# A change to a kernel

A Trainium2 kernel in Tile. Each change is traced through the code before it is run; then its result is given, and at the end why.

## The inputs

From the reference program:

~~~python
D_MODEL = 1024
BATCH = 1
SEQ = 512
DEPTH = 1
N_META = 16
GRID_W = 64
Q_BLOCK = 128
HEAD_DIM = 64
ROPE_THETA = 10000.0
EPS = 1e-6
A_HEADS = 8
A_KV_HEADS = 2
A_GROUP = A_HEADS // A_KV_HEADS
A_WIDTH = A_HEADS * HEAD_DIM
A_KV_WIDTH = A_KV_HEADS * HEAD_DIM
B_HEADS = 4
B_VDIM = 2 * HEAD_DIM
B_WIDTH = B_HEADS * B_VDIM
MIX_WIDTH = A_WIDTH + B_WIDTH
IN_WIDTH = A_WIDTH + 2 * A_KV_WIDTH + 3 * B_WIDTH
D_FF = -(-8 * D_MODEL // (3 * 256)) * 256
MLA_HEADS = 8
MLA_Q_RANK = 384
MLA_KV_RANK = 256
MLA_NOPE_DIM = 64
MLA_ROPE_DIM = 32
MLA_V_DIM = 64
MLA_QK_DIM = MLA_NOPE_DIM + MLA_ROPE_DIM
FOX_HEADS = 8
FOX_HEAD_DIM = 64
FOX_WIDTH = FOX_HEADS * FOX_HEAD_DIM
MIX_WIDTH_2 = MLA_HEADS * MLA_V_DIM + FOX_WIDTH
BLOCK_Q = 128
IN_SPLITS = (MLA_Q_RANK, MLA_KV_RANK, MLA_ROPE_DIM, FOX_WIDTH, FOX_WIDTH, FOX_WIDTH, FOX_HEADS)
IN_WIDTH_2 = sum(IN_SPLITS)
PEER_HEADS = 8
N_KEYS = 128
N_EXPERTS = N_KEYS * N_KEYS
PEER_QDIM = 256
PEER_HALF = PEER_QDIM // 2
def setup_inputs(seed=0):
    out = dict(first_inputs(seed))
    for name, value in second_inputs(seed + 1).items():
        if name != "x":
            out[name + "_2"] = value
    return out
def setup_inputs(seed=0):
    import zlib
    import numpy as np
    out = dict(_drawn_inputs(seed))
    spreads = {}
    factors = {'a_q_norm_g': 8.0,
     'a_k_norm_g': 8.0,
     'b_lambda_k1': 8.0,
     'b_lambda_q2': 8.0,
     'b_ada_2': 7.54,
     'norm1_g_2': 8.0,
     'mla_qa_g_2': 8.0,
     'mla_kva_g_2': 8.0,
     'w_uq_2': 2.899,
     'mla_q_g_2': 8.0,
     'mla_k_g_2': 8.0,
     'fox_q_g_2': 8.0,
     'fox_k_g_2': 8.0,
     'norm2_g_2': 8.0}
    for name, (base, spread) in spreads.items():
        noise = np.random.default_rng([zlib.crc32(name.encode()), seed]).standard_normal(out[name].shape)
        drawn = base * np.exp(spread * noise) if base else spread * noise
        out[name] = __import__('jax').numpy.asarray(drawn.astype(out[name].dtype))
    for name, factor in factors.items():
        out[name] = (out[name] * factor).astype(out[name].dtype)
    return out
~~~

## The kernel

This version passes the check below. Parts that the changes do not touch are left out, as marked.

~~~python
import math
from contextlib import ExitStack
import numpy as np
import concourse.bass as bass
import concourse.tile as tile
from concourse import mybir
F32 = mybir.dt.float32
F32R = mybir.dt.float32r
BF16 = mybir.dt.bfloat16
I32 = mybir.dt.int32
U32 = mybir.dt.uint32
AF = mybir.ActivationFunctionType
# ... lines 13 to 16 left out
P = 128
NTOK = 512
NMETA = 16
NKEY = NTOK + NMETA
HK = NKEY // 2
EPS = 1e-6
NF = 22
FH = NF // 2
NE2 = 128
EARLY = 24
NS = 128
TD = NTOK - NS
NROW = 6
QW = 0.95
# ... lines 31 to 37 stand in the diff
_VECS = ["ga", "gf", "g1", "g2", "bada", "gqa", "gkva", "gsub", "foxq", "foxk", "mlaq", "mlak", "bf"]
_VW = {"ga": 8, "gf": 8, "g1": 8, "g2": 8, "bada": 48, "gqa": 3, "gkva": 2, "gsub": 1, "foxq": 1, "foxk": 1,
       "mlaq": 1, "mlak": 1, "bf": 1}
def _blocks(w, nb):
    k = w.shape[0] // P
    return w.reshape(k, P, nb, P).transpose(2, 1, 0, 3).reshape(nb, P, k * P)
# ... lines 44 to 50 left out
def _arrays(i):
# ... lines 52 to 58 left out
    def heads(w, lo, n):
        return w[:, lo:lo + 64 * n].reshape(w.shape[0], n, 64)[:, :, split].reshape(w.shape[0], 64 * n)
    qa, ka, va = heads(w, 0, 8), heads(w, 512, 2), w[:, 640:768]
    qb, kb, vb = heads(w, 768, 8), heads(w, 1280, 8), w[:, 1792:2304]
    parts = [np.concatenate([ka, va], 1), qa]
    for u in range(2):
        s = slice(256 * u, 256 * u + 256)
        parts += [np.concatenate([kb[:, s], vb[:, s]], 1), qb[:, s]]
# ... lines 67 to 73 stand in the diff
    out["w_dn"] = _chunks(wd)
    wa = f["w_ada_2"].T.reshape(24, 2, P, 1024).transpose(0, 2, 1, 3).reshape(24, P, 2048)
    out["w_ada"] = wa
    w = f["w_in_2"]
    cq, ckv, kpe, fq, fk, fv, fl = np.split(w, np.cumsum([384, 256, 32, 512, 512, 512]), axis=1)
    kf = np.concatenate([kpe, fl, np.zeros((1024, 88), w.dtype)], 1)
    out["w_in2a"] = _chunks(np.concatenate(list(_blocks(np.concatenate([cq, ckv, kf], 1), 6)), 1))
    parts = []
    for u in range(2):
        s = slice(256 * u, 256 * u + 256)
# ... lines 84 to 118 left out
    a = np.concatenate([a, np.zeros((NMETA, 32), np.float32)], 0)
    invb = th ** (-np.arange(0, 64, 2, dtype=np.float32) / np.float32(64))
    b = np.concatenate([np.arange(NMETA, NKEY), np.arange(NMETA)]).astype(np.float32)[:, None] * invb
    pad = np.zeros((5 * P - NKEY, 32), np.float32)
    tab = []
    for x in (a, b):
        for fn in (np.cos, np.sin):
            tab.append(np.concatenate([fn(x), pad], 0).reshape(5, P, 32).transpose(1, 0, 2).reshape(P, 160))
# ... lines 127 to 129 left out
class Stream:
    def __init__(self, nc, raw, ring, depth):
        self.nc, self.raw, self.ring, self.depth = nc, raw, ring, depth
        self.entries, self.pieces = [], []
        self.loaded, self.split, self.freed = 0, 0, 0
# ... lines 135 to 137 left out
    def add(self, ap, widths, act=None, slow=0):
        first = len(self.pieces)
        e = len(self.entries)
        off = 0
        for w in widths:
            self.pieces.append((e, off, w, act, slow > 0 and len(self.pieces) % slow == 0))
            off += w
        self.entries.append((ap, off))
        self.left[e] = len(widths)
        return first
    def widen(self, extra):
        self.extra, self.nraw, self.third = extra, 3, self.loaded % 3
    def reserve(self, e):
        t = self.raw.tile([P, 2048], F32, tag="raw", name="raw")
        self.tiles[e] = t
        self.loaded = e + 1
        return t
    def load(self):
        while self.loaded < len(self.entries):
            e = self.loaded
# ... lines 158 to 160 left out
            if self.extra is not None and e % 3 == self.third:
# ... lines 162 to 164 left out
            self.nc.sync.dma_start(out=t[:, :w], in_=ap)
            self.tiles[e] = t
            self.loaded += 1
    def pump(self, n=99):
        nc = self.nc
        self.load()
# ... lines 171 to 177 stand in the diff
                act(src)
                self.parts[j] = None
            else:
                hi = self.ring.tile([P, 1024], F32R, tag="wh", name="wh")
                lo = self.ring.tile([P, 1024], F32R, tag="wl", name="wl")
                nc.scalar.copy(out=hi[:, :w], in_=src)
                (nc.gpsimd if slow else nc.vector).tensor_tensor(out=lo[:, :w], in0=src, in1=hi[:, :w].bitcast(F32),
                                                                 op=OP.subtract)
                self.parts[j] = (hi, lo)
            self.left[e] -= 1
            self.split += 1
            n -= 1
            self.load()
    def get(self, j):
        while self.split <= j:
            before = self.split
            self.pump(1)
            assert self.split > before, (j, self.split, self.freed)
        return self.parts[j]
    def free(self, j):
        self.freed = max(self.freed, j)
        while self.freed < len(self.pieces) and self.pieces[self.freed][3] is not None and self.freed < self.split:
            self.freed += 1
def _merge(main, filler):
    free = 0.0
    for c in main:
        free += c
        while free > 0:
            f = next(filler, None)
            if f is None:
                break
            free -= f
    for _ in filler:
        pass
def _pipeline(n, stages):
    for i in range(n + max(l for _, l in stages)):
# ... lines 214 to 217 left out
def _run(gen):
    while True:
        try:
            next(gen)
        except StopIteration as e:
            return e.value
class Program:
# ... lines 225 to 227 left out
    def build(self):
        tc, nc = self.tc, self.nc
        with ExitStack() as ctx:
# ... lines 231 to 239 left out
            self.pss = ent(name="pss", bufs=2, space=PSUM)
# ... lines 241 to 253 left out
    def bank(self, shape=(P, 512), name="b"):
        return self.psb.tile(list(shape), F32, tag="b", name=name)
    def bank2(self, name="s2"):
        return self.pss.tile([P, 2, 512], F32, tag="s2", name=name)
    def weave(self, main, slack):
        for i in main:
            self.at_step = i + 1
            self.spare = min(self.spare, 2.0) + slack(i)
            while self.spare > 0 and self.fill():
                pass
    def fill(self):
        us = next(self.filler, -1.0)
        if us < 0:
            return False
        self.spare -= us
        return True
    def since(self, step):
# ... lines 271 to 278 stand in the diff
        mm(out=out, lhsT=a[0], rhs=b[1], start=False, stop=False)
        mm(out=out, lhsT=a[1], rhs=b[0], start=False, stop=stop)
    def rsqrt(self, out, v, n):
        np_ = v.shape[0]
        self.nc.gpsimd.tensor_tensor(out=out, in0=v, in1=self.mhalf[:np_, :n], op=OP.pow)
    def constants(self):
# ... lines 285 to 299 left out
        nv = sum(_VW.values())
        self.vt = cp.tile([P, nv], F32, name="vecs")
        nc.scalar.dma_start(out=self.vt, in_=d["vecs"])
        self.v, o = {}, 0
        for n in _VECS:
            self.v[n] = self.vt[:, o:o + _VW[n]]
            o += _VW[n]
        self.mod = cp.tile([P, 48], F32, name="mod")
# ... lines 308 to 316 stand in the diff
                                 start=j == 0, stop=j == len(acc) - 1)
        v = self.small(n)
        nc.vector.tensor_scalar(out=v, in0=ps[:, :n, 0], scalar1=1.0 / width, scalar2=EPS, op0=OP.mult, op1=OP.add)
        r = self.cp.tile([P, n], F32, name=name)
        self.rsqrt(r, v, n)
        return r
# ... lines 323 to 328 left out
    def spread(self, r, n, ps):
        self.nc.tensor.matmul(out=ps[:, :n * P], lhsT=self.ones, rhs=self.diag(r, n), start=True, stop=True)
    def program(self):
        nc, d = self.nc, self.d
        self.st = st = Stream(nc, self.rawp, self.ringp, 5)
        ch = lambda name: [d[name][i] for i in range(d[name].shape[0])]
        two = [1024, 1024]
        self.pc = pc = {}
        pc["in"] = [st.add(a, two) for a in ch("w_in")][0]
        xts = [self.slot([P, 4, NKEY], name=f"xt{i}") for i in range(2)]
        self.constants()
        first = st.reserve(0)
        for i in range(2):
            s = slice(1024 * i, 1024 * i + 1024)
            nc.sync.dma_start(out=first[:, s], in_=d["w_in"][0][:, s])
# ... lines 344 to 346 left out
        pc["out"] = [st.add(a, two) for a in ch("w_out")][0]
        gu, dn, ada = ch("w_gu"), ch("w_dn"), ch("w_ada")
        pc["gu"], pc["dn"] = {}, {}
        self.n_ada = 0
        na = 0
        for h in range(2):
            for f in range(FH):
                pc["gu"][h * FH + f] = st.add(gu[h * FH + f], two)
# ... lines 355 to 357 left out
            if h == 0:
                first = [st.add(dn[i], two) for i in range(5)]
                first.append(st.add(dn[5][:, 0:1024], [1024]))
                pc["dn"][0] = first[0]
            else:
                first = [st.add(dn[5][:, 1024:2048], [1024])]
                first += [st.add(dn[i], two) for i in range(6, 11)]
                pc["dn"][1] = first[0]
# ... lines 366 to 370 left out
        pc["in2a"] = [st.add(a, two) for a in ch("w_in2a")][0]
        pc["in2f"] = [st.add(a, two) for a in ch("w_in2f")][0]
        pc["mla"] = [st.add(a, [576, 512]) for a in ch("w_mla")]
        pc["o"] = [st.add(a, two) for a in ch("w_o")][0]
        pc["pq"] = [st.add(a, two, slow=2) for a in ch("w_pq")][0]
        pu, pv = ch("pu"), ch("pv")
        pc["u"], pc["w"] = {}, {}
        for g in range(EARLY):
            pc["u"][g] = st.add(pu[g], two, slow=1)
        early, late = list(range(EARLY)), list(range(EARLY, 64))
        self.order = []
        while early or late:
            n = 2 if early else 4
            self.order += early[:2] + late[:n]
            early, late = early[2:], late[n:]
        for i, g in enumerate(self.order):
            n = self.order[i + 1] if i < 63 else 0
            if n >= EARLY:
                pc["u"][n] = st.add(pu[n], two, slow=3)
            pc["w"][g] = st.add(pv[g], two, slow=3)
# ... lines 391 to 408 left out
    def block1(self, xts):
        nc, st, d = self.nc, self.st, self.d
        ga = self.v["ga"]
        self.ah = [self.slot([P, 4, NKEY], F32R, name="ah") for _ in range(2)]
        self.al = [self.slot([P, 4, NKEY], F32R, name="al") for _ in range(2)]
# ... lines 414 to 417 left out
        xrow = [self.pt([P, 1024], name="xrow") for _ in range(5)]
        for i in range(5):
            n = P if i < 4 else NMETA
            nc.sync.dma_start(out=xrow[i][:n], in_=d["xrows"][i * P:i * P + n, :])
        for i in range(2):
            st.pump(1)
            for k in range(4 * i, 4 * i + 4):
                x = xts[i][:, k % 4, :]
                h, l = self.ah[i][:, k % 4, :], self.al[i][:, k % 4, :]
# ... lines 427 to 434 left out
        for i in range(5):
            n = P if i < 4 else NMETA
# ... lines 437 to 441 left out
        for n, c in ((P, slice(0, 4)), (NMETA, slice(4, 5))):
# ... lines 443 to 447 left out
        A, B = {"nh": 8, "dv": 64}, [{"nh": 4, "dv": 128} for _ in range(2)]
        self.late = []
        self.mixed = {}
        self.at_step, self.spare = 0, 0.0
        def constants():
            self.tab = self.rotary_tables(*loads1, self.pt)
            self.lam(lv)
        def filler():
            yield from self.proj1(A, 0, {4: constants})
# ... lines 457 to 471 stand in the diff
            pass
        self.ah = [self.slot([P, 4, NTOK], F32R, name="ah") for _ in range(2)]
        self.al = [self.slot([P, 4, NTOK], F32R, name="al") for _ in range(2)]
# ... lines 475 to 481 stand in the diff
            for j in range(2):
                self.mixed[k + 2 * i + j] = t[:, 0, j], t[:, 1, j]
    def lam(self, lv):
        nc = self.nc
        pr = self.tmp([P, 2, 64], name="lpr")
# ... lines 487 to 506 left out
    def rotary_tables(self, tr, gn, new):
        nc = self.nc
        tab = new([P, 2, 2, 4, 64], name="tab")
        meta = self.ph.tile([NMETA, 1, 2, 1, 64], F32, tag="tabm", bufs=2, name="tabm")
        for n, t, tiles, qks in ((P, tab, slice(0, 4), range(2)), (NMETA, meta, slice(4, 5), range(1, 2))):
# ... lines 512 to 525 left out
    def rotate(self, out, src, tc_, ts, n, nh, half):
        nc = self.nc
        w = 2 * half
        m1 = self.tmp([P, nh, w], name="m1")
        m2 = self.tmp([P, nh, w], name="m2")
        lead = list(src.shape[:-1])
        b = lambda t, lo, k: (t[:n, lo:lo + k].unsqueeze(1) if len(lead) == 2 else
                              t[:n, lo:lo + k].unsqueeze(1).unsqueeze(1)).to_broadcast(lead + [k])
        v = (lambda t: t[:n]) if len(lead) == 2 else (lambda t: t[:n].rearrange("p (a d) f -> p a d f", d=lead[2]))
        cut = (lambda t, lo, hi: t[:, :, lo:hi]) if len(lead) == 2 else (lambda t, lo, hi: t[:, :, :, lo:hi])
        nc.vector.tensor_tensor(out=v(m1), in0=src, in1=b(tc_, 0, w), op=OP.mult)
# ... lines 537 to 543 stand in the diff
            s = slice((k % per) * width, (k % per) * width + width)
            a = (self.ah[k // 4][:, k % 4, tok:tok + n], self.al[k // 4][:, k % 4, tok:tok + n])
# ... lines 546 to 552 stand in the diff
        nc = self.nc
        sq = self.tmp([P, nh, w], name="hsq")
        nc.scalar.activation(out=sq[:n], in_=src, func=AF.Square)
        return sq
    def head_rstd(self, sq, n, nh, by):
        nc = self.nc
# ... lines 559 to 566 left out
    def transposed(self, blocks, n, dst, tok, scale=None, rows=P):
        nc = self.nc
        nb = len(blocks)
        ps = self.bank((P, nb, P), name="tps")
        for j, s in enumerate(blocks):
            nc.tensor.transpose(out=ps[:rows, j, :n], in_=s, identity=self.ident[:n, :n])
        self.evac(dst[0][:rows, :, tok:tok + n], dst[1][:rows, :, tok:tok + n], ps[:rows, :, :n], scale)
    def evac(self, hi, lo, ps, scale=None):
        nc = self.nc
        if scale is None:
            nc.scalar.copy(out=hi, in_=ps)
            nc.vector.tensor_tensor(out=lo, in0=ps, in1=hi.bitcast(F32), op=OP.subtract)
        else:
            nc.scalar.activation(out=hi, in_=ps, func=AF.Copy, scale=scale)
            nc.vector.scalar_tensor_tensor(out=lo, in0=ps, scalar=scale, in1=hi.bitcast(F32),
                                           op0=OP.mult, op1=OP.subtract)
    def proj1(self, U, unit, then={}):
        nc, st = self.nc, self.st
        first = self.pc["in"] + (0, 6, 12)[unit]
        qfirst = first + (2 if unit == 0 else 4)
        nk = 2 if unit == 0 else 4
        dv = 128 if unit == 0 else 256
        kw = 64 * nk
        width = kw + dv
        per = 1024 // width
# ... lines 592 to 594 left out
        if unit == 0:
# ... lines 596 to 598 left out
        U["vm"] = self.ph.tile([NMETA, 256], F32, tag="vm", bufs=2, name="vm")
# ... lines 600 to 602 left out
        if unit == 0:
            U["q"] = tuple(self.slot([P, 4, NTOK], F32R, name="qt") for _ in range(2))
# ... lines 605 to 607 left out
        def keys(i, ps):
            n = P if i < 4 else NMETA
            ks = ps[:n, 0:kw].rearrange("p (h f) -> p h f", h=nk)
            ss = self.head_sq(ks, n, nk, 64)
            kr = self.tmp([P, 4, 64], name="kr")
            src = ks.unsqueeze(2).to_broadcast([n, 2, 2, 64]) if unit == 0 else ks
# ... lines 614 to 619 left out
            def scaled():
                f = self.small(4)
                if unit == 0:
# ... lines 623 to 641 left out
            def turned():
                self.transposed(self.pairs(qr, P, nb), P, U["q"], i * P)
                U["ready"] = i + 1
            return scaled, turned
        qw = 64 * nq
        for i in range(9):
# ... lines 648 to 660 stand in the diff
            if unit > 0 or i > 1:
                st.pump(2)
    def lagged(self):
        at = {}
        if len(self.late) > 0:
            at[4] = self.late[-1][0]
# ... lines 667 to 678 stand in the diff
        q = tuple(a[r, hb, t * P:t * P + P] for a in U["q"])
        for c in range(2):
            k = tuple(a[r, kb, c * HK:c * HK + HK] for a in U["k"])
            self.mm3(s[:, c, :HK], q, k, True, True)
        return s
    def neg_max(self, s, axis):
# ... lines 685 to 687 left out
    def turn1(self, p, pt, pm, s2):
        nc = self.nc
        ps = self.bank((P, 4, P), name="tp")
        m = s2[0:NMETA, 0, HK:HK + P]
# ... lines 692 to 695 left out
        nc.scalar.copy(out=pt, in_=ps)
    def turn_back(self, os, k, t, scale=None):
        ps = self.bank((P, P), name="ot")
        self.nc.tensor.transpose(out=ps, in_=os, identity=self.ident)
        hi, lo = self.mixed[k]
        self.evac(hi[:, t * P:t * P + P], lo[:, t * P:t * P + P], ps, scale)
    def attend1(self, A, B):
# ... lines 703 to 706 left out
        at = [{} for _ in todo]
        s2 = []
        def scores(i):
# ... lines 710 to 712 left out
            for hb, row, kb in ([(h // 2, 64 * (h % 2), h // 4)] if u is None else [(h, 0, h), (h, 64, h)]):
                s = self.scores1(U, hb, row, kb, t)
                s2.append(s)
                at[i]["s"].append((s[:, :, :HK], self.neg_max(s[:, :, :HK], AX.XY)))
        def exps(i):
            U, t, h, u = todo[i]
            e = at[i]
            e["sum"] = at[i - 1]["sum"] if u is None and h % 2 else self.small(2)
            e["p"] = []
            for j, (s, nb) in enumerate(e.pop("s")):
                p = self.tmp([P, NKEY], name="prob")
                c = h % 2 if u is None else j
                nc.scalar.activation(out=p.rearrange("p (a b) -> p a b", a=2), in_=s, func=AF.Exp, bias=nb,
                                     accum_out=e["sum"][:, c:c + 1])
                e["p"].append(p)
        def combine(i):
            if todo[i][3] is None:
# ... lines 730 to 733 left out
            nc.vector.reciprocal(out=r, in_=e["sum"])
            nc.vector.tensor_scalar(out=c, in0=r[:, 1:2], scalar1=e["sum"][:, 0:1], scalar2=self.nlam,
# ... lines 736 to 738 left out
        def turn(i, own, older):
            if (todo[i][3] is None) != own:
# ... lines 741 to 744 left out
            e["pm"] = self.ph.tile([NMETA, P], F32, tag="pm", bufs=3, name="pm")
            self.turn1(e.pop("p")[0], e["pt"][:, k], e["pm"], s2[older])
        def values(i):
# ... lines 748 to 750 left out
            if u is None:
                e["o"] = at[i - 1]["o"] if k else self.bank((P, 2, 64), name="o")
                o, c = e["o"][:, k], slice(64 * (h // 4), 64 * (h // 4) + 64)
            else:
                o, c = self.bank((P, P), name="o"), slice(128 * h, 128 * h + 128)
# ... lines 756 to 758 left out
            if u is None and k == 0:
                return
            e["os"] = os = self.ph.tile([P, P], F32, tag="os", bufs=4, name="os")
            if u is None:
                r = self.small(2)
                nc.vector.reciprocal(out=r, in_=e["sum"])
                nc.vector.tensor_tensor(out=os.rearrange("p (a b) -> p a b", a=2), in0=e.pop("o"),
# ... lines 766 to 770 left out
        def norm(i):
            if todo[i][3] is None:
# ... lines 773 to 778 left out
        def normed(i):
            if todo[i][3] is None:
# ... lines 781 to 783 left out
        def back(i):
            U, t, h, u = todo[i]
            if u is None:
                if h % 2:
                    if h // 2 not in self.mixed:
                        self.mix_tiles(0, 2)
                    self.turn_back(at[i].pop("os"), h // 2, t)
            else:
                k = 4 + 2 * u + h
                if k not in self.mixed:
                    self.mix_tiles(4 + 2 * u)
                self.turn_back(at[i].pop("os"), k, t, self.gsub)
        yield from _pipeline(len(todo), [(lambda i: turn(i, False, -1), 2), (scores, 0), (lambda i: turn(i, True, -2), 2),
                                         (exps, 0), (combine, 1), (values, 4), (norm, 5), (normed, 6), (back, LAST1)])
# ... lines 798 to 809 stand in the diff
                st.pump(2)
            self.add_x(dblk, ps, gate)
            if done:
                done(dblk)
    def add_x(self, k, ps, gate):
        nc, x = self.nc, self.x(k)
        if gate is None:
# ... lines 817 to 819 left out
    def split_x(self, k, g):
        nc = self.nc
        h, l = self.ah[k // 4][:, k % 4, :], self.al[k // 4][:, k % 4, :]
# ... lines 823 to 825 left out
    def square(self, k):
# ... lines 827 to 829 left out
        if k == 0:
            self.acc = [sq]
        elif k == 7:
            self.acc.append(sq)
        else:
            nc.gpsimd.tensor_tensor(out=self.acc[0], in0=self.acc[0], in1=sq, op=OP.add)
    def modulated(self, g, shift, scale, name):
# ... lines 837 to 839 left out
        r = self.rstd_cols(self.acc, 4, 1024, name + "r")
        rb = self.bank(name="rb")
        self.spread(r, 4, rb)
        self.ah = [self.slot([P, 4, NTOK], F32R, name="ah") for _ in range(2)]
        self.al = [self.slot([P, 4, NTOK], F32R, name="al") for _ in range(2)]
        for k in range(8):
            t = self.tmp([P, NTOK], name="ht")
            nc.vector.scalar_tensor_tensor(out=t, in0=self.x(k), scalar=gs[:, k:k + 1], in1=rb,
                                           op0=OP.mult, op1=OP.mult)
            h, l = self.ah[k // 4][:, k % 4, :], self.al[k // 4][:, k % 4, :]
# ... lines 850 to 868 left out
    def ffn(self):
        nc, st, pc = self.nc, self.st, self.pc
        rb = self.pt([P, NTOK], name="rbf")
        for half in range(2):
            th = [self.slot([P, 4, NTOK], F32R, name="th") for _ in range(2)]
            tl = [self.slot([P, 4, NTOK], F32R, name="tl") for _ in range(2)]
            eh = [self.pt([P, 2, NTOK], F32R, name="eh") for _ in range(2)]
# ... lines 876 to 899 stand in the diff
                nc.scalar.activation(out=s_, in_=a, func=AF.Silu)
                t = self.tmp([P, NTOK], name="su")
                nc.vector.tensor_tensor(out=t, in0=pss[1], in1=s_, op=OP.mult)
                h, l = part(th, eh, f), part(tl, el, f)
# ... lines 904 to 909 stand in the diff
            for dblk in range(8):
                ps = self.bank(name="dn")
                for f in range(FH):
                    hi, lo = st.get(pc["dn"][half] + b // 8)
                    s = slice((b % 8) * P, (b % 8) * P + P)
                    self.mm3(ps, (hi[:, s], lo[:, s]), (part(th, eh, f), part(tl, el, f)), f == 0, f == FH - 1)
                    b += 1
                    if b % 8 == 0:
                        st.free(pc["dn"][half] + b // 8)
                        st.pump(2)
                t = self.tmp([P, NTOK], name="dr")
                nc.vector.tensor_tensor(out=t, in0=ps, in1=rb, op=OP.mult)
                (nc.gpsimd if dblk < 6 else nc.vector).tensor_tensor(out=self.x(dblk), in0=self.x(dblk), in1=t, op=OP.add)
                if half == 1:
                    self.square(dblk)
        st.pump()
    def block2(self):
        nc, st, d = self.nc, self.st, self.d
# ... lines 928 to 933 left out
        U = [{} for _ in range(6)]
        self.mixed = {}
        self.late = []
        self.at_step, self.spare = 0, 0.0
        t = [self.pt([P, 2, NTOK], F32R, name="mix") for _ in range(2)]
        for k in range(2):
            self.mixed[4 + k] = t[0][:, k], t[1][:, k]
        gate = mod[:, 16:24]
        def filler():
            for u in range(2):
                yield from self.proj_fox(U[u], u)
# ... lines 945 to 951 stand in the diff
            st.pump()
            yield from self.out_part(self.pc["o"], range(4, 8), gate)
            yield from self.since(48 + LAST2)
            yield from self.out_part(self.pc["o"] + 4, range(0, 2), gate)
        self.filler = filler()
        self.weave(self.attend2(U), lambda i: 2.0 if i < 16 else 1.4)
        for _ in self.filler:
            pass
        _run(self.out_part(self.pc["o"] + 6, range(2, 4), gate, self.square))
# ... lines 961 to 1007 left out
    def compressed(self):
        nc, st = self.nc, self.st
        first = self.pc["in2a"]
# ... lines 1011 to 1015 left out
        def done(b, ps):
            if b < 5:
                acc, j = (aq, b) if b < 3 else (ak, b - 3)
                dst = self.cq if b < 3 else self.ckv
                g = (self.v["gqa"] if b < 3 else self.v["gkva"])[:, j:j + 1]
                if j == 0:
                    nc.scalar.activation(out=acc, in_=ps, func=AF.Square)
                else:
                    sq = self.tmp([P, NTOK], name="csq")
                    nc.scalar.activation(out=sq, in_=ps, func=AF.Square)
                    nc.gpsimd.tensor_tensor(out=acc, in0=acc, in1=sq, op=OP.add)
# ... lines 1027 to 1029 left out
        for grp in ((0, 1, 2), (3, 4, 5)):
            pss = [self.bank(name="c2") for _ in grp]
            for k in range(8):
                s = slice(k * P, k * P + P)
                for b, ps in zip(grp, pss):
                    hi, lo = st.get(first + b)
                    self.mm3(ps, (hi[:, s], lo[:, s]),
                             (self.ah[k // 4][:, k % 4, :], self.al[k // 4][:, k % 4, :]), k == 0, k == 7)
            st.free(first + grp[-1] + 1)
            st.pump(3)
            for b, ps in zip(grp, pss):
                done(b, ps)
        self.rq = self.rstd_cols([aq], 4, 384, "rq")
        self.rkv = self.rstd_cols([ak], 4, 256, "rkv")
# ... lines 1044 to 1048 left out
        ps = self.bank((P, 4, 40), name="kpt")
# ... lines 1050 to 1054 left out
        nc.scalar.copy(out=kcf, in_=ps)
# ... lines 1056 to 1067 left out
    def forget(self, z):
# ... lines 1069 to 1086 left out
        ps = self.bank(name="fc")[0:8]
# ... lines 1088 to 1098 left out
        for side in range(2):
# ... lines 1100 to 1105 left out
            self.frow.append(t)
    def proj_fox(self, U, unit):
        nc, st = self.nc, self.st
        first = self.pc["in2f"] + 6 * unit
        kt = self.slot([P, 2, 2, NTOK], F32R, name="kt")
        U["k"] = (kt[:, 0], kt[:, 1])
        U["v"] = self.pt([P, 4, 256], name="vt")
        qt = self.slot([P, 2, 2, NTOK], F32R, name="qt")
        U["q"] = (qt[:, 0], qt[:, 1])
        for i in range(8):
            ps = self.bank(name="pj")
# ... lines 1117 to 1129 stand in the diff
            if i < 4:
                nc.scalar.copy(out=U["v"][:, t, :], in_=ps[:, 256:512])
            u = self.head_rstd(sq, P, 4, 1.0 / 64)
            def scaled(n=n, u=u, by=1.0 if i < 4 else 0.125):
                if by != 1.0:
                    nc.vector.tensor_scalar(out=u, in0=u, scalar1=by, scalar2=None, op0=OP.mult)
# ... lines 1136 to 1140 left out
            self.late.append((scaled, turned))
            st.pump(2)
    def proj_mla(self, U, unit):
        nc, st = self.nc, self.st
        first = self.pc["mla"][unit]
        qt, kt = self.slot([P, 2, 2, NTOK], F32R, name="qt"), self.slot([P, 2, 2, NTOK], F32R, name="kt")
        U["q"], U["k"] = (qt[:, 0], qt[:, 1]), (kt[:, 0], kt[:, 1])
        if unit % 2 == 0:
            self.vm = self.pt([P, 2, 4, 128], name="vt")
        U["v"] = self.vm[:, unit % 2]
        qh, ql = st.get(first)
        kh, kl = st.get(first + 1)
        for i in range(4):
            tk = slice(i * P, i * P + P)
            pj = self.bank(name="pj")
            ps, pk = pj[:, 0:192], pj[:, 192:448]
            at = self.lagged()
            for k in range(3):
                s = slice(192 * k, 192 * k + 192)
                self.mm3(ps, (self.cq[0][:, k, tk], self.cq[1][:, k, tk]), (qh[:, s], ql[:, s]), k == 0, k == 2)
# ... lines 1161 to 1163 left out
            for k in range(2):
                s = slice(256 * k, 256 * k + 256)
                self.mm3(pk, (self.ckv[0][:, k, tk], self.ckv[1][:, k, tk]), (kh[:, s], kl[:, s]), k == 0, k == 1)
            if i == 3:
                st.free(first + 2)
# ... lines 1169 to 1175 left out
            qs, ks = qk[:, 0], qk[:, 1]
            nc.scalar.copy(out=qs[:, :, 0:64], in_=q[:, :, 0:64])
            nc.scalar.copy(out=ks[:, :, 0:64], in_=kx)
# ... lines 1179 to 1188 left out
            def scaled(i=i, qs=qs, ks=ks, u=u):
# ... lines 1190 to 1195 left out
                nc.vector.tensor_tensor(out=ks[:, :, 0:64], in0=ks[:, :, 0:64],
                                        in1=f[:, 2:4].unsqueeze(2).to_broadcast([P, 2, 64]), op=OP.mult)
                nc.vector.tensor_tensor(out=ks[:, :, 64:96], in0=self.kpr[:, i].unsqueeze(1).to_broadcast([P, 2, 32]),
                                        in1=u[:, 2:4].unsqueeze(2).to_broadcast([P, 2, 32]), op=OP.mult)
            def turned(i=i, qs=qs, ks=ks):
                self.transposed([qs[:, j, :] for j in range(2)], P, U["q"], i * P, rows=96)
                self.transposed([ks[:, j, :] for j in range(2)], P, U["k"], i * P, self.gmla[0:96], rows=96)
                U["ready"] = i + 1
            self.late.append((scaled, turned))
            st.pump(2)
            yield 0.65
    def attend2(self, units):
# ... lines 1208 to 1210 left out
        at = [{} for _ in todo]
        def scores(i):
# ... lines 1213 to 1216 left out
            at[i]["two"] = at[i - 1]["two"] if k else self.bank2()
            s = at[i]["two"][:, k, :n]
            if u < 2:
                r, blk = slice(64 * k, 64 * k + 64), h // 2
            else:
                r, blk = slice(0, 96), h
# ... lines 1223 to 1233 left out
        def exps(i):
            u, t, h = todo[i]
            e, k = at[i], h % 2
            s, nb = e.pop("s")
            n = (t + 1) * P
            e["sum"] = at[i - 1]["sum"] if k else self.small(2)
            e["p"] = self.tmp([P, n], name="prob")
            nc.scalar.activation(out=e["p"], in_=s, func=AF.Exp, bias=nb, accum_out=e["sum"][:, k:k + 1])
        def turn(i):
# ... lines 1243 to 1245 left out
            p = e.pop("p")
            ps = self.bank((P, 4, P), name="tp")
            for j in range(t + 1):
                nc.tensor.transpose(out=ps[:, j, :], in_=p[:, j * P:j * P + P], identity=self.ident)
            nc.scalar.copy(out=e["pt"][:, k, 0:t + 1, :], in_=ps[:, 0:t + 1, :])
        def values(i):
            u, t, h = todo[i]
            e, k = at[i], h % 2
            e["o"] = at[i - 1]["o"] if k else self.bank((P, 2, 64), name="ov")
# ... lines 1255 to 1257 left out
            if k:
                r = self.small(2)
                nc.vector.reciprocal(out=r, in_=e["sum"])
# ... lines 1261 to 1270 left out
        yield from _pipeline(len(todo), [(turn, 3), (scores, 0), (exps, 0), (values, 5), (back, LAST2)])
    def peer(self):
        nc, st, d, pc = self.nc, self.st, self.d, self.pc
# ... lines 1274 to 1291 left out
        for j in range(16):
            if j == 0:
                pss = [self.bank(name="qp") for _ in range(2)]
                for k in range(8):
                    s = slice(k * P, k * P + P)
                    for b in range(2):
                        hi, lo = st.get(pc["pq"] + b)
                        self.mm3(pss[b], (hi[:, s], lo[:, s]),
                                 (self.ah[k // 4][:, k % 4, :], self.al[k // 4][:, k % 4, :]), k == 0, k == 7)
            elif j >= 2:
                pss.append(self.bank(name="qp"))
                _run(self.fixed(pss[j], pc["pq"] + j, NTOK))
            st.free(pc["pq"] + j + 1)
            qp = self.tmp([P, NTOK], name="qp")
            nc.scalar.copy(out=qp, in_=pss[j])
# ... lines 1307 to 1311 left out
            st.pump(2)
        last = (15, prev)
# ... lines 1314 to 1316 left out
        self.gates_of, self.acts_of, self.loaded = {}, {}, -1
        _merge(self.gates(val, idx, last, keys), early)
        self.yres = [self.bank2(name="yres") for _ in range(2)]
        self.yres = [t[:, i, 0:TD] for t in self.yres for i in range(2)]
        self.yres += [self.bank(name="yres")[:, 0:TD] for _ in range(2)]
        self.yacc = [self.tmp([P, TD], name="yacc") for _ in range(2)]
        st.widen(lambda: self.slot([P, 2048], name="raw3"))
        w, todo = self.weights(0, self.acts_of.pop(0))
# ... lines 1325 to 1327 left out
        for i in range(64):
            self.ahead(i + 1)
# ... lines 1330 to 1334 left out
            if i < 63:
                g = self.order[i + 1]
                if g >= EARLY:
                    nxt = self.weights(i + 1, _run(self.u_phase(g, self.tick)))
                    nxt[1][0]()
                elif nxt is None:
                    nxt = self.weights(i + 1, self.acts_of.pop(i + 1))
# ... lines 1342 to 1344 left out
            at = dict(zip((3, 5), todo[1:]))
            if i == 63:
                for _ in self.rows:
                    pass
                yt = [self.bank((P, 4, P), name="yt") for _ in range(2)]
# ... lines 1350 to 1352 left out
                for k in range(8):
                    self.finish(k, slice(0, NS), yt[k // 4][:, k % 4, 0:NS])
            if i < 62 and self.order[i + 2] < EARLY:
                def at_end():
                    nonlocal nxt
                    nxt = self.weights(i + 2, self.acts_of.pop(i + 2))
# ... lines 1359 to 1366 left out
    def natural(self, i):
        nc = self.nc
        t = self.tmp([P, 4, P], name="hf")
        nc.vector.tensor_tensor(out=t, in0=self.ah[i][:, :, 0:P].bitcast(F32),
                                in1=self.al[i][:, :, 0:P].bitcast(F32), op=OP.add)
        ps = self.bank((P, 4, P), name="hn")
        for k in range(4):
            nc.tensor.transpose(out=ps[:, k, :], in_=t[:, k, :], identity=self.ident)
        nc.scalar.copy(out=self.hn[:, i * 512:i * 512 + 512].rearrange("p (a b) -> p a b", a=4), in_=ps)
    def halves(self, j, qp, keys, val, idx):
        nc = self.nc
        ps = self.bank((P, 4, P), name="sc")
# ... lines 1379 to 1381 left out
        nc.scalar.copy(out=sc, in_=ps)
        for t in (0, 2):
            self.best([(sc[:, i, :], val[:, i, j], idx[:, i, j]) for i in (t, t + 1)])
    def best(self, rows):
        nc = self.nc
        rest = [self.ph.tile([P, P], F32, tag="rest", bufs=4, name="rest")[:, 0:a.shape[-1]] for a, _, _ in rows]
# ... lines 1388 to 1391 left out
        for (a, v, ix), b in zip(rows, rest):
            nc.vector.match_replace(out=b, in_to_replace=v[:, 0:8], in_values=a, imm_value=-3e38)
        for (a, v, ix), b in zip(rows, rest):
            nc.vector.max(out=v[:, 8:16], in_=b)
        for (a, v, ix), b in zip(rows, rest):
            nc.vector.max_index(out=ix[:, 8:16], in_max=v[:, 8:16], in_values=b)
    def early_u(self):
        nc = self.nc
        for g in range(EARLY):
            ga = yield from self.u_phase(g)
            nc.scalar.dma_start(out=self.sd[g], in_=ga)
    def fixed(self, ps, j, n=TD):
        hi, lo = self.st.get(j)
        for k in range(8):
            s = slice(k * P, k * P + P)
            self.mm3(ps[:, 0:n], (hi[:, s], lo[:, s]),
                     (self.ah[k // 4][:, k % 4, NTOK - n:], self.al[k // 4][:, k % 4, NTOK - n:]), k == 0, k == 7)
            yield 0.48
    def u_phase(self, g, tick=None):
        nc, st = self.nc, self.st
        ga = self.pt([P, 2 * TD], name="ga")
        for e in range(2):
            j = self.pc["u"][g] + e
            ps = self.bank(name="ua")
            yield from self.fixed(ps, j)
            nc.scalar.activation(out=ga[:, e * TD:e * TD + TD], in_=ps[:, 0:TD], func=AF.Gelu_apprx_tanh)
            st.free(j + 1)
            st.pump(2)
# ... lines 1420 to 1422 left out
    def gates(self, val, idx, last, keys):
        nc = self.nc
        self.halves(last[0], last[1], keys, val, idx)
# ... lines 1426 to 1432 left out
        for t in range(4):
            yield from self.best_sums(val, top, topc, t)
            if t == 0:
# ... lines 1436 to 1439 left out
                yield from self.experts(sel[:, 0], ixf[:, 0], ee)
# ... lines 1441 to 1446 left out
                if NS < P:
                    yield from self.dense_gates(0, ee, gt[:, 0], NS // 32)
# ... lines 1449 to 1453 left out
        yield from self.experts(sel[:, 1], ixf[:, 1], ee)
# ... lines 1455 to 1466 left out
        self.ahead(0)
    def dense_gates(self, t, ee, gt, first):
        nc = self.nc
        ps = self.bank((P, 3, P), name="et")
# ... lines 1471 to 1474 left out
        nc.scalar.copy(out=et[:, 0:3], in_=ps)
        nc.scalar.mul(out=et[:, 3], in_=ps[:, 2], mul=-1.0)
        todo = [(blk, q) for blk in range(first, 4) for q in range(8)]
# ... lines 1478 to 1495 left out
        for n, (blk, q) in enumerate(todo):
            if q == 0:
                stage = [self.slot([P, 64, 32], name="stage") for _ in range(2)]
            if n + 1 < len(todo):
                ones(n + 1)
            o1, o2 = hot.pop(n)
            pg = self.bank((P, 4, P), name="pg")
            for i in range(4):
                nc.tensor.matmul(out=pg[:, i, :], lhsT=o1[:, i, :], rhs=o2[:, i, :], start=True, stop=True)
            for e in range(2):
                nc.scalar.copy(out=stage[e][:, :, q * 4:q * 4 + 4].rearrange("p e t -> p t e"),
# ... lines 1507 to 1569 left out
    def sparse(self):
        nc = self.nc
        buf = [self.slot([P, 2, 1024], name="rows") for _ in range(NROW // 2)]
# ... lines 1573 to 1607 left out
    def ahead(self, i):
        nc = self.nc
        for k in (i, i + 1, i + 2):
            if k >= 64 or k <= self.loaded:
                continue
            self.loaded = k
# ... lines 1614 to 1623 left out
    def weights(self, i, ga):
# ... lines 1625 to 1629 left out
        def gated():
            for e in range(2):
                a = ga[:, e * TD:e * TD + TD].rearrange("p (b t) -> p b t", b=TD // 32)
                nc.gpsimd.tensor_tensor(out=a, in0=a, in1=gt[:, :, 2 * (g % 2) + e, :], op=OP.mult)
        return (wh, wl), (gated, lambda: nc.scalar.copy(out=wh, in_=ga),
                          lambda: nc.vector.tensor_tensor(out=wl, in0=ga, in1=wh.bitcast(F32), op=OP.subtract))
    def v_phase(self, i, w, at):
        nc, st = self.nc, self.st
        j = self.pc["w"][self.order[i]]
        vv = [st.get(j), st.get(j + 1)]
        for n, k in enumerate((0, 1, 6, 2, 3, 7, 4, 5)):
            if n in at:
                at[n]()
            s = slice(k * P, k * P + P)
# ... lines 1644 to 1646 left out
            else:
                o = self.bank(name="yv")[:, 0:TD]
                f = l = True
            for e in range(2):
                c = slice(e * TD, e * TD + TD)
                self.mm3(o, (vv[e][0][:, s], vv[e][1][:, s]), (w[0][:, c], w[1][:, c]), f and e == 0, l and e == 1)
# ... lines 1653 to 1658 left out
            if n in (3, 5):
                st.pump(2)
            if i == 63:
                self.finish(k, slice(NS, NTOK), y if k >= 6 else o)
                nc.sync.dma_start(out=self.out[k * P:(k + 1) * P, :], in_=self.x(k))
            self.tick(0.96 * ROWS)
        st.free(j + 2)
        st.pump(2)
def kernel(**inputs):
    import concourse.bacc as _bacc
    from concourse.bass_utils import run_bass_kernel_spmd as _run_spmd
# ... lines 1670 to 1680 left out
~~~

## The check

Each version is built for the chip and then run in the instruction-level simulator with its race detector on. The run must end, and the outputs must be finite and agree with the reference within bounds. A version can fail by a data race, a semaphore race, a deadlock, NaN or inf, wrong values, a read of memory that it has not written, or a refusal by the build. The simulator fills memory that was never written with NaN and refuses most reads of bytes that still belong to an earlier tile. Tile gives a tile its slot at its first write; tiles of one tag take their slots in the order in which the code first writes them, while other ready work may be reordered; a deadlock over slots is found when the kernel is built.

## Change 1, to the kernel above

~~~diff
--- before.py
+++ after.py
@@ -31,7 +31,7 @@
 QR = 0.4
 ROWS = 0.28
 LAST1 = 7
-SL1 = (2.0, 5.0, 3.0, 1.5)
+SL1 = (2.1, 5.0, 1.5, 1.0)
 LAST2 = 8
 NEG = -1e30
 MAGIC = 12582912.0
@@ -67,7 +67,7 @@
     out["w_in"] = _chunks(np.concatenate([_rows(p) for p in parts], 1))
     wo = f["w_out"][0]
     out["w_out"] = np.concatenate([_chunks(np.concatenate(list(_blocks(w, 8)), 1))
-                                   for w in (wo[:512], wo[512:768], wo[768:])])
+                                   for w in (wo[:512], wo[512:])])
     wg, wu = _blocks(f["w_gate"][0], NF), _blocks(f["w_up"][0], NF)
     out["w_gu"] = np.concatenate([wg, wu], 2)
     wd = f["w_down"][0].reshape(2, FH, P, 8, P).transpose(2, 0, 3, 1, 4).reshape(P, 2 * 8 * FH * P)
@@ -171,7 +171,7 @@
         while n > 0 and self.split < len(self.pieces):
             j = self.split
             e, off, w, act, slow = self.pieces[j]
-            if j - self.freed >= self.depth or e >= self.loaded:
+            if sum(p[3] is None for p in self.pieces[self.freed:j]) >= self.depth or e >= self.loaded:
                 break
             src = self.tiles[e][:, off:off + w]
             if act is not None:
@@ -271,8 +271,10 @@
         while self.at_step < step:
             yield -1.0
     def require(self, U, t):
+        spare = self.spare
         while U.get("ready", 0) <= t:
             assert self.fill(), "the filler waits for what waits for it"
+        self.spare = max(self.spare, min(spare, 0.0))
     def mm3(self, out, a, b, start, stop):
         mm = self.nc.tensor.matmul
         mm(out=out, lhsT=a[0], rhs=b[0], start=start, stop=False)
@@ -308,9 +310,9 @@
     def row(self, lo, n):
         a = self.d["rows"][0:1, lo:lo + n]
         return bass.AP(tensor=a.tensor, offset=a.offset, ap=[[0, P], [1, n]])
-    def rstd_cols(self, acc, n, width, name):
-        nc = self.nc
-        ps = self.bank((P, 4, 96), name="ssb")
+    def rstd_cols(self, acc, n, width, name, ps=None):
+        nc = self.nc
+        ps = self.bank((P, 4, 96), name="ssb") if ps is None else ps[:, 0, 0:384].rearrange("p (a b) -> p a b", a=4)
         for i in range(n):
             for j, a in enumerate(acc):
                 nc.tensor.matmul(out=ps[:, i, :], lhsT=a[:, i * P:(i + 1) * P], rhs=self.ones[:, 0:96],
@@ -457,15 +459,13 @@
             yield from self.proj1(B[0], 1)
             yield from self.since(30)
             yield from self.proj1(B[1], 2)
-            yield from self.flush()
             st.pump()
             self.xr = [self.slot([P, 4, NTOK], name=f"xr{i}") for i in range(2)]
             for i in range(2):
                 nc.gpsimd.dma_start(out=self.xr[i],
                                     in_=d["xt"][i].rearrange("p (k t) -> p k t", k=4)[:, :, 0:NTOK])
+            yield from self.since(32 + LAST1)
             yield from self.out_part(self.pc["out"], range(0, 4))
-            yield from self.since(40 + LAST1)
-            yield from self.out_part(self.pc["out"] + 4, range(4, 6))
         self.filler = filler()
         self.weave(self.attend1(A, B), lambda i: SL1[0] if i < 32 else SL1[1] if i < 40 else SL1[2] if i < 48 else SL1[3])
         for _ in self.filler:
@@ -475,7 +475,7 @@
         def done(k):
             self.split_x(k, self.v["gf"])
             self.square(k)
-        _run(self.out_part(self.pc["out"] + 6, range(6, 8), done=done))
+        _run(self.out_part(self.pc["out"] + 4, range(4, 8), done=done))
     def mix_tiles(self, k, n=1):
         for i in range(n):
             t = self.slot([P, 2, 2, NTOK], F32R, name="mix")
@@ -537,7 +537,7 @@
         nc.vector.tensor_tensor(out=cut(v(m2), 0, half), in0=cut(src, half, w), in1=b(ts, 0, half), op=OP.mult)
         nc.vector.tensor_tensor(out=cut(v(m2), half, w), in0=cut(src, 0, half), in1=b(ts, half, half), op=OP.mult)
         nc.gpsimd.tensor_tensor(out=out, in0=m1[:n], in1=m2[:n], op=OP.add)
-    def products(self, ps, tok, n, first, width, per, at=None, ahead=False):
+    def products(self, ps, tok, n, first, width, per, at=None, last=False):
         st = self.st
         for k in range(8):
             hi, lo = st.get(first + k // per)
@@ -546,7 +546,8 @@
             self.mm3(ps[:n, :width], a, (hi[:, s], lo[:, s]), k == 0, k == 7)
             if at and k in at:
                 at[k]()
-            if k % 2 and ahead:
+            if last and (k + 1) % per == 0:
+                st.free(first + k // per + 1)
                 st.pump(1)
             yield 3 * max(width, 256) / 2400
     def head_sq(self, src, n, nh, w):
@@ -648,13 +649,9 @@
             ps = self.bank(name="pj")
             at = self.lagged()
             if i < 5:
-                yield from self.products(ps, i * P, P if i < 4 else NMETA, first, width, per, at, unit > 0 and i == 0)
+                yield from self.products(ps, i * P, P if i < 4 else NMETA, first, width, per, at, i == 4)
             else:
-                yield from self.products(ps, (i - 5) * P, P, qfirst, qw, 1024 // qw, at)
-            if i == 4:
-                st.free(first + width // 128)
-            if i == 8:
-                st.free(qfirst + qw // 128)
+                yield from self.products(ps, (i - 5) * P, P, qfirst, qw, 1024 // qw, at, i == 8)
             self.late.append(keys(i, ps) if i < 5 else queries(i - 5, ps))
             if i in then:
                 then[i]()
@@ -667,12 +664,6 @@
         if len(self.late) > 1:
             at[2] = self.late[-2][1]
         return at
-    def flush(self):
-        late, self.late = self.late, []
-        late[-1][0]()
-        late[-2][1]()
-        yield 1.0
-        late[-1][1]()
     def scores1(self, U, hb, row, kb, t):
         s = self.bank2()
         r = slice(row, row + 64)
@@ -798,12 +789,18 @@
     def out_part(self, first, ks, gate=None, done=None):
         st = self.st
         per = 1024 // (len(ks) * P)
+        at = {}
+        if self.late:
+            at = dict(zip((0, 2, 6), (self.late[-1][0], self.late[-2][1], self.late[-1][1])))
+            self.late = []
         for dblk in range(8):
             hi, lo = st.get(first + dblk // per)
             ps = self.bank(name="po")
             for n, k in enumerate(ks):
                 o = (dblk % per * len(ks) + n) * P
                 self.mm3(ps, (hi[:, o:o + P], lo[:, o:o + P]), self.mixed[k], n == 0, n == len(ks) - 1)
+                if at:
+                    at.pop(dblk * len(ks) + n, lambda: None)()
                 yield 0.65
             if dblk % per == per - 1:
                 st.free(first + dblk // per + 1)
@@ -876,24 +873,12 @@
             el = [self.pt([P, 2, NTOK], F32R, name="el") for _ in range(2)]
             def part(a, e, f):
                 return a[f // 4][:, f % 4] if f < 8 else e[(f - 8) // 2][:, (f - 8) % 2]
-            for f in range(FH):
-                j = pc["gu"][half * FH + f]
-                pss = []
-                for which in range(2):
-                    hi, lo = st.get(j + which)
-                    ps = self.bank(name="gu")
-                    for k in range(8):
-                        s = slice(k * P, k * P + P)
-                        self.mm3(ps, (hi[:, s], lo[:, s]),
-                                 (self.ah[k // 4][:, k % 4, :], self.al[k // 4][:, k % 4, :]), k == 0, k == 7)
-                    st.free(j + which + 1)
-                    pss.append(ps)
-                    st.pump(2)
-                if half == 0 and f == 0:
-                    r = self.rstd_cols(self.acc, 4, 1024, "rf")
-                    rb_ps = self.bank(name="rb")
-                    self.spread(r, 4, rb_ps)
-                    nc.scalar.copy(out=rb, in_=rb_ps)
+            def products(ps, j, k):
+                hi, lo = st.get(j)
+                s = slice(k * P, k * P + P)
+                self.mm3(ps, (hi[:, s], lo[:, s]), (self.ah[k // 4][:, k % 4, :], self.al[k // 4][:, k % 4, :]),
+                         k == 0, k == 7)
+            def gated(f, pss):
                 a = self.tmp([P, NTOK], name="gr")
                 nc.vector.tensor_tensor(out=a, in0=pss[0], in1=rb, op=OP.mult)
                 s_ = self.tmp([P, NTOK], name="sl")
@@ -904,6 +889,33 @@
                 nc.scalar.copy(out=h, in_=t)
                 nc.vector.tensor_tensor(out=l, in0=t, in1=h.bitcast(F32), op=OP.subtract)
                 st.pump(2)
+            for f in range(FH):
+                j = pc["gu"][half * FH + f]
+                if half == 0 and f == 0:
+                    four = [(self.bank(name="gu"), pc["gu"][i // 2] + i % 2) for i in range(4)]
+                    for k in range(8):
+                        for ps, i in four:
+                            products(ps, i, k)
+                    pss = [ps for ps, _ in four[0:2]]
+                    r = self.rstd_cols(self.acc, 4, 1024, "rf", self.bank2())
+                    st.free(j + 2)
+                    st.pump(2)
+                    rb_ps = self.bank2()[:, 0]
+                    self.spread(r, 4, rb_ps)
+                    nc.scalar.copy(out=rb, in_=rb_ps)
+                elif half == 0 and f == 1:
+                    pss = [ps for ps, _ in four[2:4]]
+                    st.free(j + 2)
+                else:
+                    pss = []
+                    for which in range(2):
+                        ps = self.bank(name="gu")
+                        for k in range(8):
+                            products(ps, j + which, k)
+                        st.free(j + which + 1)
+                        pss.append(ps)
+                        st.pump(2)
+                gated(f, pss)
                 if half == 0 and f == 2:
                     self.trig2()
             b = 0
@@ -945,7 +957,6 @@
             for u in range(4):
                 yield from self.since((16, 16, 37, 40)[u])
                 yield from self.proj_mla(U[2 + u], u)
-            yield from self.flush()
             self.xr = [self.slot([P, 4, NTOK], name=f"xr{i}") for i in range(2)]
             for k in range(8):
                 nc.gpsimd.dma_start(out=self.x(k), in_=xd[k])
@@ -1117,13 +1128,9 @@
             at = self.lagged()
             t = i % 4
             if i < 4:
-                yield from self.products(ps, t * P, P, first, 512, 2, at)
+                yield from self.products(ps, t * P, P, first, 512, 2, at, i == 3)
             else:
-                yield from self.products(ps, t * P, P, first + 4, 256, 4, at)
-            if i == 3:
-                st.free(first + 4)
-            if i == 7:
-                st.free(first + 6)
+                yield from self.products(ps, t * P, P, first + 4, 256, 4, at, i == 7)
             sq = self.head_sq(ps[:, 0:256].rearrange("p (h f) -> p h f", h=4), P, 4, 64)
             n = self.tmp([P, 4, 64], name="fn")
             nc.scalar.copy(out=n.rearrange("p h f -> p (h f)"), in_=ps[:, 0:256])
~~~

### Trace

1. Inventory, in diff order.
 - `SL1`: filler pacing only.
 - `w_out`: host layout becomes two groups of 512 rows.
 - `pump`: the depth test counts only pieces without `act`.
 - `require`: restores `spare` after forced fills.
 - `rstd_cols`: optional PSUM argument.
 - block1 filler: `flush` dropped, `since(32 + LAST1)` added before `out_part(range(0, 4))`, middle part dropped. Last call is now `+4, range(4, 8)`.
 - `products`: `last` frees each piece and pumps. `proj1` and `proj_fox` lose their own frees.
 - `flush` removed. `out_part` runs the late closures.
 - `ffn`: the first two `f` share a k loop over four `b` banks, with norm work on tag `s2`.
 - block2: `flush` dropped.

2. `w_out` layout. `_blocks(w, 8)` for 512 rows gives 8 blocks of [128, 512], so 4096 columns. `st.add(a, two)` implies 2048-wide chunks, so that is 2 chunks and 4 pieces. Two groups give 4 chunks and 8 pieces, the old total (4+2+2). In `out_part(pc["out"] + 4, range(4, 8))`, `per` = 1024/512 = 2, so dblk 7 reads piece +7 at `o = (1*4+n)*128`, at most 896. The block for row group n of output block dblk sits there. `wo[512:]` rows match `mixed[4..7]`. Indices agree.

3. Does a freed piece still have a reader? In `products`, unit 0 keys have width 256, `per` 4: at i == 4, k=3 frees first+1 and k=7 frees first+2. The removed line freed first + 256//128 = first+2. Units 1 and 2: width 512, `per` 2, frees first+1 to first+4. Queries of unit 0: `qw` 512, frees up to qfirst+4. Queries of later units: 256, `per` 4, up to qfirst+2. Fox: first+4, then first+4+2 = first+6. Each free follows the last `mm3` on that piece in the last token trip, so no later `get` names it. The removed `ahead` pumping only prefetched, and `get` pumps on demand. Every use is ahead of the free point.

4. Ring depth. A piece with `act` sets `self.parts[j] = None` and takes no `wh` or `wl` tile, so counting only `p[3] is None` still limits unfreed ring tiles to 5, as before. Four pieces must be held at once in `ffn`: gu0 (2) and gu1 (2), perhaps with `act` pieces between them. The ring count before the fourth is 3, below 5, so `get`'s assert holds on this condition. `e >= self.loaded` is served by `load` as raw tiles empty in order. The load gate is in left-out lines and unchanged.

5. Can the filler stall on its own condition? B1's final `ready` is now set inside `out_part`, after `since(39)`. `attend1` handles A in 0..31, B0 in 32..39 and B1 in 40..47, as the old `since(40 + LAST1)` and the slack ranges show. When main runs step 40, `weave` has set `at_step` to 40, so `since(39)` has passed and `fill` returns True until `ready` is 4. B0's last closures run in B1's first `products`, behind `since(30)` and before step 36 first needs one of them. Unit 5 in block2 is needed at step 56, and nothing gates that `out_part` beyond `since(40)`. No assert fires.

6. Are all the closures run, in the right order? After trip 8, `late[-1][0]`, `late[-2][1]` and `late[-1][1]` are outstanding, since `lagged` runs the scaled one at k=4 and the older turned one at k=2. `out_part` places exactly these at counts 0, 2 and 6, reached at dblk 0 n=0, dblk 0 n=2 and dblk 1 n=2. `at.pop(..., lambda: None)` is a no-op elsewhere. `self.late = []` prevents repeats in the other `out_part` calls. The order is the removed `flush`'s.

7. `mixed` readers. `out_part(range(0, 4))` needs A's last `back` at step 31+7=38; `at_step` ≥ 39 means step 38 is emitted. For block2's `range(4, 8)`, fox ends at item 31 and its back is at step 39, covered by `since(40)` of the last MLA unit. The final `range(4, 8)` of block1 runs after `weave` ends. `done(dblk)` follows `add_x`, and both partial sums have reached `x(dblk)` by then. Nothing reads early.

8. Held tiles. `require` now forgives debt, so the filler runs earlier and may sit at `since(30)` or `since(39)` with closures outstanding. Could the `kr`/query temporaries starve main? At most the same two or three tiles are held as in steady `lagged` flow, and slots come from a free pool, so the hold is not rotated against. `yacc` already holds `tmp` tiles through a long phase. B1's query and key tiles were first written by earlier turned closures, so moving the last ones past `xr` adds no new slot claim. `xr` can use the slots of the old `ah`/`al`, whose readers, B1's products, are already emitted. Pool sizes are in left-out lines, and earlier B1 work overlapping A's tail leaves some uncertainty.

9. PSUM in `ffn`. `pss` has bufs=2 with two banks each, 4 of 8 banks; the size of `psb` is left out, and 4 banks remain. `four` takes four `b` tiles at once. Would a fifth be needed before release? `rstd_cols` gets `self.bank2()`, and `rb_ps` is `self.bank2()[:, 0]`, both tag `s2`. The four are read by `gated(0)` and `gated(1)`, and the next `gu` bank at f=2 comes after both. Earlier `po` banks are consumed by `add_x`. Four suffice if `psb` owns the rest, as `yres` plus working banks later suggest.

10. Shapes and accumulation there. `ps[:, 0, 0:384]` rearranged with a=4 gives [128, 4, 96], matching `ps[:, i, :]` and the `ones[:, 0:96]` rhs. The spread writes 512 fp32, one bank. The Trainium skill's PSUM page says an opening matmul clears written bits over its own bank; the four interleaved groups are in four separate tiles, each padded to a bank, so none clears another's. `nc.scalar.copy` writes `rb` before `gated(0)` reads it.

11. Remaining `ffn` order. At f=0, `st.free(j + 2)` follows all products. At f=1, `four[2:4]` maps to pc["gu"][1] and +1, gate then up, as `gated` expects in `pss[0]` and `pss[1]`. `trig2` still runs after f=2. In `out_part`, the turned transposes take their own bank beside the open `po`, the same pairing as with `pj` before.

12. Weighing. No index, ordering or operand fault was found. The riskiest new access is the four simultaneous `gu` banks, closed by the norm moving to `s2` and by both `gated` calls preceding the next `gu`. A slot deadlock from the altered pacing is the main residual. The forecast is a pass.

Verdict before the run: it passes the check (chance of passing: 83 in 100).

### Result

The version passed the check.

## Why change 1 passed

A near version read memory that it had not written, or went out of bounds:

~~~text
RuntimeError: Attempt to read data for sbuf tensor mix_992 (id: 199) accessed memory that's potentially conflicting with
  - xt1_87 (line 245, 
~~~

From that version to this one:

~~~diff
--- before.py
+++ after.py
@@ -465,4 +465,5 @@
                 nc.gpsimd.dma_start(out=self.xr[i],
                                     in_=d["xt"][i].rearrange("p (k t) -> p k t", k=4)[:, :, 0:NTOK])
+            yield from self.since(32 + LAST1)
             yield from self.out_part(self.pc["out"], range(0, 4))
         self.filler = filler()
~~~

The easiest place to break was the new gate before the first output projection. `attend1` writes `mixed[0]` to `mixed[3]` through `turn_back` in stage `(back, LAST1)`. A's last item is 31, so that write is emitted at step 31 + 7 = 38. `out_part(self.pc["out"], range(0, 4))` reads all 512 columns of those tiles as matmul operands. `weave` sets `at_step = i + 1`, so `yield from self.since(32 + LAST1)`, which waits for 39, holds the reads until step 38 has been emitted.

The near version differs only by lacking that line. The filler could then run on from B1's projection into `out_part` while some `back` calls were still to come. `SL1` and the debt forgiven in `require` both set that pace. Tile gives a tile its slot at its first write, here an earlier `back`, so a read of columns whose own `back` is not yet emitted finds bytes of the previous owner. The message says this: a read of `mix_992` met bytes of `xt1_87`. It does not name the reading instruction; `mm3` in `out_part` is likely.

The gate does not block B1's last closures, now run inside `out_part`: B1 starts at item 40, when `at_step` is already 40. The rule comes from the checker's stated behaviour and the message; the step count comes from the code.

On a chip. No chip run of this version is shown, and a pass in the simulator leaves that open.

The trace in hindsight. The forecast was right. Step 7 decided it: last A `back` at 38, gate at 39, and the near run confirms that this gate is needed. Step 5 closes the opposite risk, that the gate stalls B1's final `ready`. Recounted: 4 + 4 pieces for `w_out`, closures at counts 0, 2 and 6, fox freeing first+4 and first+6, block2's fox backs ending at 39.

Step 12 did not name the access that the near version broke; it ranked the four `gu` banks first. Step 8 (slot pools), step 9 (size of `psb`) and step 4 (the load gate) rested on left-out lines or a guess. The pass settles these doubts for the build and simulator, including the slot deadlock left open in step 12.

To carry over. When filler work is re-paced or a projection is moved earlier, compute the step at which the last producer of each tile it reads is emitted, and check that the gate before the reader waits for that step plus one. Check too that nothing the main stream requires before that gate opens sits behind it.
